# A change to a kernel

A Trainium2 kernel in Tile. Each change is traced through the code before it is run; then its result is given, and at the end why.

## The inputs

From the reference program:

~~~python
D_MODEL = 1024
BATCH = 1
SEQ = 512
DEPTH = 1
DEC_BATCH = 8
DEC_SEQ = 1
PAST_LEN = 2048
PAGE_SIZE = 128
RET_DK = 256
RET_HEADS = D_MODEL // RET_DK
RET_DV = 2 * RET_DK
RET_QK = RET_HEADS * RET_DK
RET_V = RET_HEADS * RET_DV
RET_CHUNK = 128
ROPE_BASE = 10000.0
ATT_GROUPS = ((128, 1), (512, 4), (2048, 16))
N_GROUPS = len(ATT_GROUPS)
ATT_HPG = 4
ATT_HD = 128
ATT_HEADS = N_GROUPS * ATT_HPG
ATT_W = ATT_HEADS * ATT_HD
ATT_OUT = ATT_HPG * ATT_HD
ATT_STREAM_WIN = 128
FFN_HIDDEN = -(-8 * D_MODEL // (3 * 256)) * 256
EPS = 1e-6
IN_WIDTHS = (RET_QK, RET_QK, RET_V, RET_V, ATT_W, ATT_W, ATT_W, D_MODEL, D_MODEL)
IN_TOTAL = sum(IN_WIDTHS)
IN_SPLIT_IDX = tuple(int(c) for c in np.cumsum(IN_WIDTHS)[:-1])
kernel_name = "retnet_longnet_gated_hybrid"
_drawn_inputs = setup_inputs
def setup_inputs(seed: int = 0) -> dict:
    key = jax.random.key(seed)
    ks = jax.random.split(key, 16)
    nrm = jax.random.normal
    f32 = jnp.float32
    return {
        "x_prompt": nrm(ks[0], (BATCH, SEQ, D_MODEL), f32),
        "x_sample": nrm(ks[1], (DEC_BATCH, DEC_SEQ, D_MODEL), f32),
        "state_ret": 0.1 * nrm(ks[2], (DEPTH, DEC_BATCH, RET_HEADS, RET_DK, RET_DV), f32),
        "cache_kv_w128": nrm(ks[3], (DEPTH, DEC_BATCH, min(ATT_GROUPS[0][0], PAST_LEN), 2, ATT_HPG, ATT_HD), f32),
        "cache_kv_w512": nrm(ks[4], (DEPTH, DEC_BATCH, min(ATT_GROUPS[1][0], PAST_LEN), 2, ATT_HPG, ATT_HD), f32),
        "cache_kv_w2048": nrm(ks[5], (DEPTH, DEC_BATCH, min(ATT_GROUPS[2][0], PAST_LEN), 2, ATT_HPG, ATT_HD), f32),
        "ln1_g": 1.0 + 0.02 * nrm(ks[6], (DEPTH, D_MODEL), f32),
        "w_in": nrm(ks[7], (DEPTH, D_MODEL, IN_TOTAL), f32) * D_MODEL ** -0.5,
        "ret_gn_g": 1.0 + 0.02 * nrm(ks[8], (DEPTH, RET_V), f32),
        "w_pa": nrm(ks[9], (DEPTH, RET_V, D_MODEL), f32) * RET_V ** -0.5,
        "w_pb": nrm(ks[10], (DEPTH, ATT_OUT, D_MODEL), f32) * ATT_OUT ** -0.5,
        "w_o": nrm(ks[11], (DEPTH, D_MODEL, D_MODEL), f32) * D_MODEL ** -0.5,
        "ln2_g": 1.0 + 0.02 * nrm(ks[12], (DEPTH, D_MODEL), f32),
        "w_ffn_in": nrm(ks[13], (DEPTH, D_MODEL, 2 * FFN_HIDDEN), f32) * D_MODEL ** -0.5,
        "w_ffn_out": nrm(ks[14], (DEPTH, FFN_HIDDEN, D_MODEL), f32) * FFN_HIDDEN ** -0.5,
        "lnf_g": 1.0 + 0.02 * nrm(ks[15], (D_MODEL,), f32),
    }
def setup_inputs(seed=0):
    import zlib
    import numpy as np
    out = dict(_drawn_inputs(seed))
    spreads = {}
    factors = {'ret_gn_g': 8.0,
     'ln2_g': 4.059,
     'lnf_g': 8.016,
     'cache_kv_w128': 4.132,
     'cache_kv_w512': 4.227,
     'cache_kv_w2048': 4.32}
    for name, (base, spread) in spreads.items():
        noise = np.random.default_rng([zlib.crc32(name.encode()), seed]).standard_normal(out[name].shape)
        drawn = base * np.exp(spread * noise) if base else spread * noise
        out[name] = __import__('jax').numpy.asarray(drawn.astype(out[name].dtype))
    for name, factor in factors.items():
        out[name] = (out[name] * factor).astype(out[name].dtype)
    return out
~~~

## The kernel

This version passes the check below. Parts that the changes do not touch are left out, as marked.

~~~python
from collections import deque
from contextlib import ExitStack
import concourse.bass as bass
import concourse.tile as tile
from concourse import mybir
from concourse._compat import with_exitstack
F32 = mybir.dt.float32
F32R = mybir.dt.float32r
AF = mybir.ActivationFunctionType
ALU = mybir.AluOpType
AX = mybir.AxisListType
PSUM = bass.MemoryType.PSUM
DRAM = bass.MemoryType.DRAM
EPS = 1e-6
T, NS, C, D = 512, 8, 520, 1024
HF, HT = 260, 256
RH, DK, DV = 4, 256, 512
AH, HD = 4, 128
DILS = (1, 4, 16)
NFF = 22
NSUB = 194
GAMMA = [1.0 - 2.0 ** (-5.0 - h) for h in range(RH)]
# ... lines 23 to 28 left out
):
# ... lines 30 to 33 left out
    V, A, G_, PE, SP = nc.vector, nc.scalar, nc.gpsimd, nc.tensor, nc.sync
    cpool = ctx.enter_context(tc.tile_pool(name="cpool", bufs=1))
    wpool = ctx.enter_context(tc.tile_pool(name="wpool", bufs=3))
    bpool = ctx.enter_context(tc.tile_pool(name="bpool", bufs=1))
    dpool = ctx.enter_context(tc.tile_pool(name="dpool", bufs=1, space=DRAM))
    pmain = ctx.enter_context(tc.tile_pool(name="pmain", bufs=2, space=PSUM))
    pside = ctx.enter_context(tc.tile_pool(name="pside", bufs=3, space=PSUM))
    ctx.enter_context(tc.manual_schedule())
    def open_pool(name, side):
        return tc.alloc_tile_pool(name=name, bufs=1, side=side, reuse_waits="tile")
    def halves(ap):
        return ap.rearrange("p (f c) -> p f c", f=2)
    def tokv(ap):
        return halves(ap)[:, :, :HT]
    def smpv(ap):
        return halves(ap)[:, :, HT:HF]
    def tcol(t):
        return t + (4 if t >= HT else 0)
    def f32(ap):
        return ap.bitcast(F32)
    rp = open_pool("rp", "right")
    vec = cpool.tile([128, 40], F32, name="vec")
    warm = cpool.tile([128, 1], F32, name="warm")
# ... lines 57 to 59 left out
    om = rp.tile([128, NS, 32], F32, name="om")
    G_.memset(om, 0.0)
    G_.memset(om.rearrange("p b m -> p (b m)")[:, ::33], 1.0)
    xa = rp.tile([128, 4, C], F32, tag="g", name="xa")
    xb = [rp.tile([128, C], F32, tag="st", bufs=8, name=f"xb{i}") for i in range(4)]
    xraw = [xa[:, k, :] for k in range(4)] + xb
    cst = cpool.tile([128, 276], F32, name="cst")
# ... lines 67 to 75 left out
    delayed = []
    def later(n, fn):
        delayed.append([n, fn])
    def run_delayed(all_=False):
        for e in list(delayed):
            e[0] -= 1
            if all_ or e[0] <= 0:
                delayed.remove(e)
                e[1]()
    def step(name):
        q = tracks[name]
        while q:
            try:
                next(q[0])
                return
            except StopIteration:
                q.popleft()
    def pump():
        run_delayed()
        for name in pattern[tick[0] % len(pattern)]:
            step(name)
        tick[0] += 1
    def drain(name=None, all_=True):
        for nm in (name,) if name else ("P", "S"):
            while tracks[nm]:
                run_delayed()
                step(nm)
        if not name:
            run_delayed(True)
    def push(name, gen):
        tracks[name].append(gen)
        return gen
    def finish(name, gen):
        while gen in tracks[name]:
            run_delayed()
            step(name)
    raw, split = {}, {}
    NRAW = 4
    def load_sub(s):
        if s < NSUB:
            raw[s] = wpool.tile([128, 1024], F32, tag="raw", bufs=NRAW, name=f"raw{s}")
            SP.dma_start(raw[s], wall[s])
    def split_sub(s):
        if s >= NSUB or s in split:
            return
        r = raw.pop(s)
        h = wpool.tile([128, 1024], F32R, tag="wh", name=f"wh{s}")
        l = wpool.tile([128, 1024], F32R, tag="wl", name=f"wl{s}")
        A.activation(h, r, AF.Copy)
        split[s] = (h, l)
        def low():
            V.tensor_tensor(l, r, f32(h), op=ALU.subtract)
            load_sub(s + NRAW)
        later(2, low)
    tr = rp.tile([128, 2, C], F32, name="tr")
    for s in range(2):
        raw[s] = wpool.tile([128, 1024], F32, tag="raw", bufs=NRAW, name=f"raw{s}")
# ... lines 133 to 147 left out
    def product(pm, n, k, nk, src, fs):
        h, l = split[n // 8]
        j = n % 8
        wh, wl = h[:, j * 128:(j + 1) * 128], l[:, j * 128:(j + 1) * 128]
        xh, xl = src(k)
        for w, x, first, last in ((wh, xh, k == 0, False), (wh, xl, False, False), (wl, xh, False, k == nk - 1)):
            for f in fs:
                PE.matmul(pm[:, f, :HF], w, x[:, f * HF:(f + 1) * HF], start=first, stop=last)
    def unit(nk, src, evac=None):
        pm = pmain.tile([128, 2, 512], F32, tag="pm", name="pm")
        for k in range(nk):
            n = pos[0]
            pos[0] += 1
            if n % 8 == 0:
                for s in range(3):
                    split_sub(n // 8 + s)
            product(pm, n, k, nk, src, (0, 1))
            pump()
        if evac:
            evac(pm[:, :, :HF])
        return pm[:, :, :HF]
    def sbank(name="sp"):
        return pside.tile([128, 512], F32, tag="s", name=name)
    def abank(name="acc"):
        return pside.tile([128, 512], F32, tag="acc", bufs=1, name=name)
    def pe_T(out, in_, n=128):
        PE.transpose(out, in_, ident[:n, :n])
    BL = 65
    def rstd_rows(pool, ssq, rows, ncol, n, tag):
        v = pool.tile([128, 8], F32, tag=tag + "v", bufs=2, name="v")
        V.tensor_scalar(v[:rows, :ncol], ssq, 1.0 / n, EPS, op0=ALU.mult, op1=ALU.add)
        r = pool.tile([128, 8], F32, tag=tag + "r", bufs=2, name="r")
        G_.tensor_tensor(r[:rows, :ncol], v[:rows, :ncol], mhalf[:rows].to_broadcast([rows, ncol]), op=ALU.pow)
        return r
    def bcast_cols(out, r, rows, ncol):
        for j in range(ncol):
            PE.matmul(out[:, j, :], r[:rows, j:j + 1].to_broadcast([rows, 128]), ident[:rows, :rows],
                      start=True, stop=True)
    X0 = bpool.tile([128, 16, C], F32R, tag="bg", name="X0")
    X = bpool.tile([128, 16, C], F32R, tag="bx", name="X")
    def tmp(name="t"):
        return rp.tile([128, C], F32, tag="t", bufs=6, name=name)
    sp = sbank("warmup")
    for i in range(5):
        PE.matmul(sp[:, :256], om[:, :4, :].rearrange("p b m -> p (b m)"), om.rearrange("p b m -> p (b m)"), start=True,
                  stop=True)
    def x0_split(k):
        A.activation(X0[:, k, :], xraw[k], AF.Copy, scale=g1v[:, k:k + 1])
        V.scalar_tensor_tensor(X0[:, 8 + k, :], xraw[k], g1v[:, k:k + 1], f32(X0[:, k, :]), op0=ALU.mult,
                               op1=ALU.subtract)
    for s in range(2):
        split[s] = tuple(wpool.tile([128, 1024], F32R, tag=t, name=f"{t}{s}") for t in ("wh", "wl"))
    def w_split(s, i):
        q = slice(512 * i, 512 * i + 512)
        (h, l), r = split[s], raw[s]
        A.activation(h[:, q], r[:, q], AF.Copy)
        V.tensor_tensor(l[:, q], r[:, q], f32(h[:, q]), op=ALU.subtract)
    for i in range(2):
        if i:
# ... lines 207 to 216 left out
    rs1 = rp.tile([128, C], F32, tag="rs", name="rs1")
    sqa = rp.tile([128, 2, C], F32, tag="kth", name="sqa")
# ... lines 219 to 223 left out
    def gen_norm1():
        for _ in range(13):
# ... lines 226 to 229 left out
        for k in range(5, 8):
            sqs.append(tmp("sq"))
            A.activation(sqs[-1], xraw[k], AF.Square)
        yield
        for sq in sqs + [sqa[:, 0, :]]:
            V.tensor_tensor(ss, ss, sq, op=ALU.add)
        for _ in range(9):
            yield
        sp = sbank()
        for j in range(8):
            PE.matmul(sp[:BL, j:j + 1], ss[:, BL * j:BL * j + BL], ones1, start=True, stop=True)
        yield
        r = rstd_rows(rp, sp[:BL, :8], BL, 8, D, "n1")
        for _ in range(6):
            yield
        sps = (sbank(), sbank())
        for f in range(2):
            bcast_cols(sps[f][:, :HF].rearrange("p (j c) -> p j c", c=BL), r[:, 4 * f:4 * f + 4], BL, 4)
        yield
        for f in range(2):
            V.tensor_copy(rs1[:, f * HF:(f + 1) * HF], sps[f][:, :HF])
    def norm_rot(tens, which):
        for t, rv in ((tens[which], tokv(rs1)), (tens[which + "s"], smpv(rs1))):
            for i in range(2):
                G_.tensor_tensor(halves(t[:, i, :]), halves(t[:, i, :]), rv, op=ALU.mult)
    def gen_xnorm():
        def parts(k, xn):
            A.activation(X[:, k, :], xn, AF.Copy)
            later(2, lambda: V.tensor_tensor(X[:, 8 + k, :], xn, f32(X[:, k, :]), op=ALU.subtract))
        last = None
        for k in range(9):
            if k < 8:
                xn = tmp("xn")
                A.activation(xn, xraw[k], AF.Copy, scale=g1v[:, k:k + 1])
                G_.tensor_tensor(xn, xn, rs1, op=ALU.mult)
                yield
            if k:
                parts(k - 1, last)
                yield
            last = xn
    def x0src(k):
        return X0[:, k, :], X0[:, 8 + k, :]
    def xsrc(k):
        return X[:, k, :], X[:, 8 + k, :]
    SCO = (0, 512, 896, 1152)
    scs = [rp.tile([128, 1408], F32R, name=f"sc{i}") for i in range(2)]
    for i in range(2):
        G_.memset(f32(scs[i][:, 1152:1280]), 0.0)
    rd = [dpool.tile([1, T], F32, name=f"rd{h}") for h in range(RH)]
    vd = [dpool.tile([8, DV], F32, name=f"vd{h}") for h in range(RH)]
    for h in range(RH):
        Dt = rp.tile([128, T], F32, tag="Dt", bufs=1, name="Dt")
        A.dma_start(Dt, dmat[:, h, :])
        tens = {}
        def rot(which):
            st = {}
            cosv, sinv = halves(tr[:, 0, :]), halves(tr[:, 1, :])
            def ev0(pm):
                a, b = tmp("ra"), tmp("rb")
                V.tensor_tensor(halves(a), pm, cosv, op=ALU.mult)
                V.tensor_tensor(halves(b), pm, sinv, op=ALU.mult)
                st["a"], st["b"] = a, b
            def ev1(pm):
                a, b = st["a"], st["b"]
                full = rp.tile([128, 2, T], F32, tag=which + "T", name=which + "T")
                smp = rp.tile([128, 2, NS], F32, tag=which + "s", bufs=2, name=which + "s")
                c = tmp("rc")
                V.tensor_tensor(halves(c), pm, sinv, op=ALU.mult)
                d = tmp("rd")
                V.tensor_tensor(halves(d), pm, cosv, op=ALU.mult)
                for i, (u, w, op) in enumerate(((a, c, ALU.subtract), (b, d, ALU.add))):
                    V.tensor_tensor(halves(full[:, i, :]), tokv(u), tokv(w), op=op)
                    V.tensor_tensor(halves(smp[:, i, :]), smpv(u), smpv(w), op=op)
                if which == "k":
                    V.tensor_scalar(smp, smp, DK ** -0.5, None, op0=ALU.mult)
                tens[which], tens[which + "s"] = full, smp
            return ev0, ev1
        def gen_scores(h, tens, Dt):
            kt = [rp.tile([128, 4, DK], F32R, tag="kt" + i, name="kt" + i) for i in "hl"]
            tens["kt"] = kt
            q, k = tens["q"], tens["k"]
            for _ in range(3 if h else 8):
                yield
            for jb in range(4):
                n = T - 128 * jb
                sp = sbank()
                for dt in range(2):
                    PE.matmul(sp[:, :n], k[:, dt, jb * 128:(jb + 1) * 128], q[:, dt, jb * 128:], start=dt == 0,
                              stop=dt == 1)
                yield
                t = tmp("sc")
                o = SCO[jb] + (128 if jb == 3 else 0)
                hi, lo = scs[0][:, o:o + n], scs[1][:, o:o + n]
                V.tensor_tensor(t[:, :n], sp[:, :n], Dt[:, :n], op=ALU.mult)
                A.activation(hi, t[:, :n], AF.Copy)
                later(2, lambda hi=hi, lo=lo, t=t, n=n: V.tensor_tensor(lo, t[:, :n], f32(hi), op=ALU.subtract))
            for jp in range(2):
                sp = sbank()
                for i in range(2):
                    for dt in range(2):
                        jb = 2 * jp + i
                        pe_T(sp[:, i * 256 + dt * 128:i * 256 + dt * 128 + 128], k[:, dt, jb * 128:(jb + 1) * 128])
                yield
                for i in range(2):
                    jb = 2 * jp + i
                    A.activation(kt[0][:, jb, :], sp[:, i * 256:(i + 1) * 256], AF.Copy, scale=kdec[:, h, jb:jb + 1])
                yield
                for i in range(2):
                    jb = 2 * jp + i
                    V.scalar_tensor_tensor(kt[1][:, jb, :], sp[:, i * 256:(i + 1) * 256], kdec[:, h, jb:jb + 1],
                                           f32(kt[0][:, jb, :]), op0=ALU.mult, op1=ALU.subtract)
        def gen_vT(h, c, vT, tens):
            yield
            sp = sbank()
            for jb in range(4):
                pe_T(sp[:, jb * 128:(jb + 1) * 128], vT[:, tcol(128 * jb):tcol(128 * jb) + 128])
            yield
            spv = sp.rearrange("p (j c) -> p j c", j=4)
            hi, lo = (v[:, :, c * 128:(c + 1) * 128] for v in tens["v"])
            A.activation(hi, spv, AF.Copy)
            yield
            V.tensor_tensor(lo, spv, f32(hi), op=ALU.subtract)
        def gen_out(h, tens):
            v, kt = tens["v"], tens["kt"]
            three = ((0, 0), (0, 1), (1, 0))
            acc = rp.tile([128, T], F32, tag="rs", name="ssa")
            for c in range(4):
                sp = sbank()
                for jb in range(4):
                    i0 = min(jb * 128, HT)
                    for x, y in three:
                        PE.matmul(sp[:, i0:], v[x][:, jb, c * 128:(c + 1) * 128], scs[y][:, SCO[jb]:SCO[jb] + T - i0],
                                  start=jb == 0 and x == y, stop=jb == 3 and x == 1)
                    if jb == 0:
                        yield
                yield
                A.activation(tokv(GT[:, 4 * h + c, :]), halves(sp), AF.Copy)
                if c == 0:
                    A.activation(acc, sp, AF.Square)
                else:
                    sq = tmp("sq")
                    A.activation(sq[:, :T], sp, AF.Square)
                    later(2, lambda sq=sq: G_.tensor_tensor(acc, acc, sq[:, :T], op=ALU.add))
            for dt in range(2):
                sp = sbank()
                for jb in range(4):
                    for x, y in three:
                        PE.matmul(sp, kt[x][:, jb, dt * 128:(dt + 1) * 128], v[y][:, jb, :], start=jb == 0 and x == y,
                                  stop=jb == 3 and x == 1)
                    if jb % 2:
                        yield
                sf = tmp("sf")
                A.activation(sf[:, :DV], sp, AF.Copy)
                yield
                later(2, lambda sf=sf, dt=dt: SP.dma_start(s_p[0, 0, h, dt * 128:(dt + 1) * 128, :], sf[:, :DV]))
            sp = sbank()
            for j in range(4):
                PE.matmul(sp[:, j:j + 1], acc[:, j * 128:(j + 1) * 128], ones1, start=True, stop=True)
            yield
            r = rstd_rows(rp, sp[:, :4], 128, 4, DV, "gn")
            rs = rp.tile([128, T], F32, tag="rs", name="rs")
            yield
            SP.dma_start(rd[h].rearrange("o (j p) -> p (o j)", p=128), r[:, :4])
            SP.dma_start(rs, rd[h].to_broadcast([128, T]))
            for _ in range(4):
                yield
            for c in range(4):
                o = tokv(GT[:, 4 * h + c, :])
                V.scalar_tensor_tensor(o, o, gnv[:, 4 * h + c:4 * h + c + 1], halves(rs), op0=ALU.mult, op1=ALU.mult)
                yield
                G_.tensor_tensor(o, o, tokv(tens["g"][:, c, :]), op=ALU.mult)
                yield
        def gen_sample(h, tens):
            qs, ks, vs = tens["qs"], tens["ks"], tens["vs"]
            sp = sbank()
            for c in range(4):
                pe_T(sp[:NS, c * 128:(c + 1) * 128], vs[:, c, :])
            yield
            vrow = tmp("vrow")
            V.tensor_copy(vrow[:NS, :DV], sp[:NS, :])
            vbs, sts = {}, {}
            def load_state(i):
                if i < 2 * NS:
                    sts[i] = rp.tile([128, DV], F32, tag="st", bufs=8, name="st")
                    SP.dma_start(sts[i], state[0, i // 2, h, i % 2 * 128:i % 2 * 128 + 128, :])
            def load_v(b):
                if b < NS:
                    vbs[b] = rp.tile([128, DV], F32, tag="vb", bufs=2, name="vb")
                    SP.dma_start(vbs[b], vd[h][b:b + 1, :].to_broadcast([128, DV]))
            kvs = {}
            def outer(i):
                if i < 2 * NS:
                    b, dt = divmod(i, 2)
                    kvs[i] = tmp("kv")
                    A.activation(kvs[i][:, :DV], vbs[b], AF.Copy, scale=ks[:, dt, b:b + 1])
            ys = {}
            def store(i):
                SP.dma_start(s_s[0, i // 2, h, i % 2 * 128:i % 2 * 128 + 128, :], sts[i])
                later(6, lambda: load_state(i + 8))
            def first(i):
                b = i // 2
                ys[b] = rp.tile([128, DV], F32, tag="y", bufs=4, name="y")
                A.activation(ys[b], sts[i], AF.Copy, scale=qs[:, 0, b:b + 1])
                later(2, lambda: store(i))
            def second(i):
                b = i // 2
                V.scalar_tensor_tensor(ys[b], sts[i], qs[:, 1, b:b + 1], ys[b], op0=ALU.mult, op1=ALU.add)
                later(2, lambda: store(i))
            for i in range(2):
                load_state(i)
            yield
            SP.dma_start(vd[h], vrow[:NS, :DV])
            load_v(0)
            load_v(1)
            for i in range(2, 8):
                load_state(i)
            acc = abank("oacc")
            for _ in range(6):
                yield
            outer(0)
            yield
            for i in range(2 * NS):
                b, dt = divmod(i, 2)
                outer(i + 1)
                V.scalar_tensor_tensor(sts[i], sts[i], GAMMA[h], kvs.pop(i)[:, :DV], op0=ALU.mult, op1=ALU.add)
                if dt:
                    load_v(b + 2)
                later(1, lambda i=i, f=second if dt else first: f(i))
                yield
                if i % 8 == 7:
                    yield
                    yield
                    for bb in range(b - 3, b + 1):
                        j = bb % 4
                        PE.matmul(acc[32 * j:32 * j + 32, :], om[:, bb, :], ys[bb], start=b == 3, stop=b == NS - 1,
                                  tile_position=(0, 32 * j), skip_group_check=True)
                    yield
            oa = tmp("oa")
            V.tensor_copy(oa[:, :DV], acc)
            yield
            sp = sbank()
            for c in range(4):
                PE.matmul(sp[:, c * 8:(c + 1) * 8], oa[:, c * 128:(c + 1) * 128], bones[:, :NS], start=True, stop=True)
            yield
            os_ = rp.tile([128, 2, 32], F32, tag="os", name="os")
            V.tensor_copy(os_[:, 0, :], sp[:, :32])
            V.tensor_tensor(os_[:, 1, :], os_[:, 0, :], os_[:, 0, :], op=ALU.mult)
            yield
            sp = sbank()
            PE.matmul(sp[:, :32], ones1.to_broadcast([128, 128]), os_[:, 1, :], start=True, stop=True)
            yield
            ss = rp.tile([128, NS], F32, tag="ss", bufs=1, name="ss")
            V.tensor_reduce(ss, sp[:, :32].rearrange("p (c b) -> p b c", c=4), AX.X, ALU.add)
            r = rstd_rows(rp, ss, 128, NS, DV, "gs")
            yield
            yield
            for c in range(4):
                o = os_[:, 0, c * 8:(c + 1) * 8]
                V.scalar_tensor_tensor(o, o, gnv[:, 4 * h + c:4 * h + c + 1], r, op0=ALU.mult, op1=ALU.mult)
                V.tensor_tensor(smpv(GT[:, 4 * h + c, :]), o.rearrange("p (f b) -> p f b", f=2),
                                tens["gs"][:, c, :].rearrange("p (f b) -> p f b", f=2), op=ALU.mult)
                if c % 2:
                    yield
        src = x0src if h == 0 else xsrc
        for which in ("q", "k"):
            e0, e1 = rot(which)
            if h == 0 and which == "q":
                pattern[:] = ["P"]
                push("P", gen_norm1())
                pms = [pmain.tile([128, 2, 512], F32, tag="pm", name="pm") for _ in range(2)]
                for u, k in [(u, k) for k in range(4) for u in range(2)] + [(u, k) for u in range(2) for k in range(4, 8)]:
                    product(pms[u], 8 * u + k, k, 8, src, (0, 1))
                    if u and k == 4:
                        split_sub(2)
                    pump()
                    if k == 7:
                        (e0, e1)[u](pms[u][:, :, :HF])
                pos[0] = 16
            elif h == 0:
                unit(8, src, e0)
                p1 = unit(8, src)
                drain("P")
                e1(p1)
                norm_rot(tens, "q")
                norm_rot(tens, "k")
                push("S", gen_xnorm())
                pattern[:] = ["P", "S"]
            else:
                unit(8, src, e0)
                unit(8, src, e1)
        push("P", gen_scores(h, tens, Dt))
        tens["v"] = [rp.tile([128, 4, DV], F32R, tag="v" + i, bufs=1, name="v" + i) for i in "hl"]
        tens["vs"] = rp.tile([128, 4, NS], F32, tag="vs", bufs=2, name="vs")
        for c in range(4):
            def ev_v(pm, c=c):
                vT = tmp("vT")
                if h == 0:
                    V.tensor_tensor(halves(vT), pm, halves(rs1), op=ALU.mult)
                    V.tensor_copy(halves(tens["vs"][:, c, :]), smpv(vT))
                else:
                    A.activation(halves(vT), pm, AF.Copy)
                    V.tensor_copy(halves(tens["vs"][:, c, :]), pm[:, :, HT:HF])
                push("P", gen_vT(h, c, vT, tens))
            unit(8, src, ev_v)
        if h:
            finish("P", go)
        else:
            drain("S")
        if h == 0:
            GT = bpool.tile([128, 16, C], F32, tag="bg", name="GT")
        go = push("P", gen_out(h, tens))
        if h:
            finish("S", gs)
        gs = push("S", gen_sample(h, tens))
        tens["g"] = rp.tile([128, 4, C], F32, tag="g", bufs=1, name="g")
        tens["gs"] = rp.tile([128, 4, NS], F32, tag="gs", bufs=2, name="gs")
        for c in range(4):
            def ev_g(pm, c=c, tens=tens):
                g = tens["g"][:, c, :]
                A.activation(halves(g), pm, AF.Silu)
                later(1, lambda: V.tensor_copy(halves(tens["gs"][:, c, :]), smpv(g)))
            unit(8, xsrc, ev_g)
    sgp = [None, None]
    SG = {}
    GC = ((0, 1, 2), (3, 4, 5, 6, 7))
    def open_gates(i):
        sgp[i] = open_pool(f"sg{i}", "left")
        n = len(GC[i])
        t = sgp[i].tile([128, 2 * n, C], F32, name=f"SG{i}")
        for j, c in enumerate(GC[i]):
            SG[0, c], SG[1, c] = t[:, j, :], t[:, n + j, :]
    def gate(c, w):
        def ev_gate(pm, s=SG[w, c]):
            A.activation(halves(s), pm, AF.Tanh, scale=0.5)
            later(1, lambda: V.tensor_scalar(s, s, 0.5, 0.5, op0=ALU.mult, op1=ALU.add))
        unit(8, xsrc, ev_gate)
    open_gates(0)
    for c in GC[0]:
        for w in range(2):
            gate(c, w)
    drain()
    rp.release()
    olp = open_pool("olp", "left")
    OT = olp.tile([128, 2, AH, C], F32R, name="OT")
    sT = olp.tile([128, 3, 3, 128], F32, name="sT")
    V.memset(sT, 0.0)
    srow = olp.tile([128, 3, 2, 128], F32, name="srow")
    ap = open_pool("ap", "right")
    amk = ap.tile([128, 512], F32, name="amk")
    SP.dma_start(amk, amask)
    mask0 = amk[:, 0:256]
    masks = (None, amk[:, 256:384], amk[:, 384:512])
    d0 = [dpool.tile([T, 2], F32, name=f"d0{h}") for h in range(AH)]
    cd = [dpool.tile([1, 3 * T], F32, name=f"cd{h}") for h in range(AH)]
    qd = [dpool.tile([128, 128], F32, name=f"qd{g}") for g in range(3)]
    def gen_att(g, h, got, head):
        qT, kT, vT = got[0], got[1], got[2]
        vtok = ap.tile([128, 4, HD], F32, tag="vtok", bufs=2, name="vtok")
        ktok = ap.tile([128, 4, HD], F32, tag="ktok", bufs=2, name="ktok")
        stt = head["st0"] if g == 0 else head["st12"]
        o = 2 * (g - 1) if g else 0
        S = ap.tile([128, 4, 256 if g == 0 else 128], F32, tag=f"S{min(g, 1)}", bufs=1 if g == 0 else 2, name="S")
        ng = ap.tile([128, 4], F32, tag="ng", bufs=2, name="ng")
        yield
        yield
        if g == 0:
            for bp in range(2):
                sp = sbank()
                for i in range(2):
                    b = 2 * bp + i
                    lo = 128 if b == 0 else 0
                    PE.matmul(sp[:, i * 256 + lo:(i + 1) * 256], qT[:, b * 128:(b + 1) * 128],
                              kT[:, (b - 1) * 128 + lo:(b + 1) * 128], start=True, stop=True)
                yield
                for i in range(2):
                    b = 2 * bp + i
                    lo = 128 if b == 0 else 0
                    V.tensor_tensor_reduce(S[:, b, lo:], sp[:, i * 256 + lo:(i + 1) * 256], mask0[:, lo:], 1.0, -3e38,
                                           op0=ALU.add, op1=ALU.max, accum_out=stt[:, b, o:o + 1])
        else:
            sp = sbank()
            for b in range(4):
                PE.matmul(sp[:, b * 128:(b + 1) * 128], qT[:, b * 128:(b + 1) * 128], kT[:, b * 128:(b + 1) * 128],
                          start=True, stop=True)
            yield
# ... lines 615 to 618 left out
        for b in range(4):
            lo = 128 if g == 0 and b == 0 else 0
            A.activation(S[:, b, lo:], S[:, b, lo:], AF.Exp, bias=ng[:, b:b + 1], accum_out=stt[:, b, o + 1:o + 2])
        if g == 0:
            yield
        sp = sbank()
        for b in range(4):
            pe_T(sp[:, b * 128:(b + 1) * 128], vT[:, b * 128:(b + 1) * 128])
        yield
        A.activation(vtok, sp.rearrange("p (j c) -> p j c", j=4), AF.Copy)
        blks = (3,) if g == 0 else range(4)
        sp = sbank()
# ... lines 631 to 633 left out
        b0 = blks[0]
        A.activation(ktok[:, b0:, :], sp[:, b0 * 128:].rearrange("p (j c) -> p j c", c=128), AF.Copy)
        def kvout():
            for which, t in ((0, ktok), (1, vtok)):
                if g == 0:
                    SP.dma_start(kvps[g][0, 0, :, which, h, :], t[:, 3, :])
                else:
                    SP.dma_start(kvps[g][0, 0, :, which, h, :].rearrange("(i r) d -> i r d", r=4), t)
        later(3, kvout)
        parts = [(b, 128) for b in range(4)] + [(b, 0) for b in range(1, 4)] if g == 0 else [(b, 0) for b in range(4)]
        where = {}
        for i0 in range(0, len(parts), 4):
            sp = sbank()
            pt = ap.tile([128, 512], F32, tag="pt", bufs=3, name="pt")
            part = parts[i0:i0 + 4]
            for i, (b, lo) in enumerate(part):
                pe_T(sp[:, i * 128:(i + 1) * 128], S[:, b, lo:lo + 128])
                where[b, lo] = pt[:, i * 128:(i + 1) * 128]
            yield
            n = 128 * len(part)
            V.tensor_copy(pt[:, :n], sp[:, :n])
        yield
        sp = sbank()
        for b in range(4):
            src = [(b, 0, b)] if g else [(b, 128, b)] + ([(b, 0, b - 1)] if b else [])
            for i, (bb, lo, kb) in enumerate(src):
                PE.matmul(sp[:, b * 128:(b + 1) * 128], vtok[:, kb, :], where[bb, lo], start=i == 0, stop=i == len(src) - 1)
        yield
        A.activation(head["O"][:, g, :], sp, AF.Copy)
    def gen_combine(h, head, after):
        while after in tracks["P"]:
            yield
        st0, st12, O = head["st0"], head["st12"], head["O"]
        m0 = ap.tile([128, 4, 2], F32, tag="m0", name="m0")
# ... lines 668 to 670 left out
        for _ in range(4):
# ... lines 672 to 674 left out
        M = ap.tile([128, 4, 1], F32, tag="M", name="M")
        V.tensor_tensor(M, ms[0], ms[1], op=ALU.max)
        V.tensor_tensor(M, M, ms[2], op=ALU.max)
        E = ap.tile([128, 3, 4, 1], F32, tag="E", name="E")
        for g in range(3):
            V.tensor_tensor(E[:, g], ms[g], M, op=ALU.subtract)
        A.activation(E, E, AF.Exp)
        yield
        W = ap.tile([128, 3, 4, 1], F32, tag="W", name="W")
# ... lines 684 to 691 left out
        cb = ap.tile([128, 3, T], F32, tag="cb", name="cb")
        SP.dma_start(cd[h].rearrange("o (g p r) -> p (o g) r", g=3, r=4), E.rearrange("p g r o -> p g (r o)"))
        SP.dma_start(cb.rearrange("p g t -> p (g t)"), cd[h].to_broadcast([128, 3 * T]))
        for _ in range(4):
            yield
        def mod4(t):
            return t.rearrange("p (i r) -> p r i", r=4)
        def res(t):
            return t.rearrange("p (r i) -> p r i", r=4)
# ... lines 701 to 709 left out
        yield
        A.activation(tokv(OT[:, 0, h, :]), halves(t), AF.Copy)
        yield
        V.tensor_tensor(tokv(OT[:, 1, h, :]), halves(t), tokv(f32(OT[:, 0, h, :])), op=ALU.subtract)
        yield
    def gen_srow(g):
        sp = sbank()
# ... lines 717 to 719 left out
        qr = ap.tile([128, 128], F32, tag="qr", bufs=2, name="qr")
        A.activation(qr, sp[:, :128], AF.Copy)
        A.activation(srow[:, g].rearrange("p i c -> p (i c)"), sp[:, 128:384], AF.Copy)
        def out():
            SP.dma_start(qd[g], qr)
            for h in range(AH):
                SP.dma_start(kvss[g][0, :, 0, :, h, :], srow[32 * h:32 * h + 8, g])
        later(3, out)
        yield
    for h in range(AH):
        head = {"st0": ap.tile([128, 4, 2], F32, tag="st0", bufs=2, name="st0"),
                "st12": ap.tile([128, 4, 4], F32, tag="st12", bufs=2, name="st12"),
                "O": ap.tile([128, 3, T], F32, tag="O", bufs=2, name="O")}
        for g in range(3):
            got = {}
            def ev(pm, i, scale, g=g, h=h, got=got):
                t = ap.tile([128, T], F32, tag="qkv"[i] + "T", bufs=2, name="qkv"[i] + "T")
                if g == 0:
                    A.activation(halves(t), pm[:, :, :HT], AF.Copy, scale=scale)
                else:
                    A.activation(t.rearrange("p (r f i) -> p r f i", r=4, f=2),
                                 pm[:, :, :HT].rearrange("p f (i r) -> p r f i", r=4), AF.Copy, scale=scale)
                V.tensor_scalar(sT[:, g, i, 32 * h:32 * h + 8].rearrange("p (f c) -> p f c", f=2), pm[:, :, HT:HF], scale,
                                None, op0=ALU.mult)
                got[i] = t
            for i in range(3):
                unit(8, xsrc, lambda pm, i=i: ev(pm, i, HD ** -0.5 if i == 0 else 1.0))
            ga = push("P", gen_att(g, h, got, head))
        finish("S", gc) if h else None
# ... lines 749 to 758 left out
    GA = glp.tile([128, 16, C], F32R, name="GA")
    GS = {}
    def gsplit(k, t, i):
        GS[k] = (t[:, i, :], t[:, i + 1, :])
        A.activation(GS[k][0], GT[:, k, :], AF.Copy)
        later(1, lambda: V.tensor_tensor(GS[k][1], GT[:, k, :], f32(GS[k][0]), op=ALU.subtract))
    def gen_gsplit():
        for k in range(8):
            gsplit(k, GA, 2 * k)
            yield
# ... lines 769 to 772 left out
    def gen_satt(sa):
        Pm = sa.tile([128, 3, 1024], F32, name="Pm")
        G_.memset(Pm, 0.0)
        S = sa.tile([128, 3, 128], F32, name="Ss")
        G_.memset(S, 0.0)
        work = [(g, b) for g in range(3) for b in range(0, NS, 2)]
        area = bpool.tile([128, 16 * C], F32, tag="bg", name="area")
        def kvbuf(i, n=4):
            return area[:, i % n * 1024:i % n * 1024 + 1024].rearrange("p (u c) -> p u c", u=2)
        def qbuf(i):
            return area[:, 4096 + i % 3 * 1024:4096 + i % 3 * 1024 + 1024].rearrange("p (u c) -> p u c", u=2)
        pr = area[:, 7168:8192].rearrange("p (u c) -> p u c", u=2)
        def loadkv(i, which):
            if i < len(work):
                g, b = work[i]
                src = caches[g][0, b:b + 2, :, which, :, :].rearrange("b (j d) h e -> d j b (h e)", d=DILS[g])[0]
                SP.dma_start(kvbuf(i, 7 if which else 4), src)
        def loadq(i):
            if i < len(work):
                g, b = work[i]
                for u in range(2):
                    src = bass.AP(tensor=qd[g].tensor, offset=qd[g].offset + (b + u) * 128,
                                  ap=[[0, 128], [32 * 128, 4], [1, 128]])
                    SP.dma_start(qbuf(i)[:, u, :].rearrange("p (h e) -> p h e", h=4), src)
# ... lines 797 to 799 left out
        for _ in range(4):
            yield
        for i, (g, b) in enumerate(work):
            for u in range(2):
                for h in range(AH):
# ... lines 805 to 811 left out
        ps = sa.tile([128, 3, 128], F32, name="ps")
# ... lines 813 to 816 left out
        for _ in range(3):
            yield
        sp = sbank()
        for g in range(3):
            pe_T(sp[:, g * 128:(g + 1) * 128], S[:, g, :])
        for g in range(3):
            PE.matmul(sp[:, 384 + g:385 + g], ps[:, g, :], ones1, start=True, stop=True)
        yield
        mx = sa.tile([128, 4], F32, name="mx")
        V.tensor_reduce(mx[:, 0:1], sp[:, :387], AX.X, ALU.max, negate=True)
        Pr = sa.tile([128, 388], F32, name="Pr")
# ... lines 828 to 830 left out
        for _ in range(3):
            yield
        sp = sbank()
# ... lines 834 to 839 left out
        for _ in range(3):
            yield
        acc = abank("sacc")
        for i, (g, b) in enumerate(work):
            vt = kvbuf(i, 7)
            for u in range(2):
                for h in range(AH):
                    PE.matmul(acc[32 * h:32 * h + 32, :128], Pm[:, g, (b + u) * 128 + h * 32:(b + u) * 128 + h * 32 + 32],
                              vt[:, u, h * 128:(h + 1) * 128], start=i == 0 and u == 0,
                              stop=i == len(work) - 1 and u == 1, tile_position=(0, 32 * h), skip_group_check=True)
            yield
            loadkv(i + 7, 1)
        o = sa.tile([128, 128], F32, name="so")
# ... lines 853 to 857 left out
        sp = sbank()
# ... lines 859 to 861 left out
        for f in range(2):
            hi = OT[:, 0, :, f * HF + HT:(f + 1) * HF]
            A.activation(hi, sv[:, :, 4 * f:4 * f + 4], AF.Copy)
            V.tensor_tensor(OT[:, 1, :, f * HF + HT:(f + 1) * HF], sv[:, :, 4 * f:4 * f + 4], f32(hi), op=ALU.subtract)
        yield
    GB = bpool.tile([128, 16, C], F32R, tag="bx", name="GB")
# ... lines 868 to 872 left out
    for c in range(8):
        def ev_a(pm, c=c):
            s = halves(SG[0, c])
            V.tensor_tensor(s, s, pm, op=ALU.mult)
        if c == 6:
            pattern[:] = ["S", "S", ""]
        unit(16, lambda k: GS[k], ev_a)
    drain()
    M = bpool.tile([128, 16, C], F32R, tag="bg", name="M")
    for c in range(8):
        def ev_b(pm, c=c):
            s = halves(SG[1, c])
            V.tensor_tensor(s, s, pm, op=ALU.mult)
            G_.tensor_tensor(SG[0, c], SG[0, c], SG[1, c], op=ALU.add)
            later(3, lambda: A.activation(M[:, c, :], SG[0, c], AF.Copy))
            later(6, lambda: V.tensor_tensor(M[:, 8 + c, :], SG[0, c], f32(M[:, c, :]), op=ALU.subtract))
        unit(4, lambda k: (OT[:, 0, k, :], OT[:, 1, k, :]), ev_b)
    glp.release()
    sgp[1].release()
# ... lines 892 to 894 left out
    hT = hp.tile([128, 8, C], F32, name="hT")
    rs2 = hp.tile([128, C], F32, name="rs2")
    fp = open_pool("fp", "right")
    X2 = bpool.tile([128, 16, C], F32R, tag="bx", name="X2")
    acc2 = fp.tile([128, C], F32, name="acc2")
    xres = {}
    def ftmp(name):
        return fp.tile([128, C], F32, tag="t", bufs=6, name=name)
    def load_x(c):
        if c < 8:
            xres[c] = fp.tile([128, C], F32, tag="xr", bufs=2, name="xr")
            SP.dma_start(xres[c], xT[:, c, :])
    load_x(0)
    load_x(1)
    for c in range(8):
        def ev_o(pm, c=c):
# ... lines 911 to 913 left out
            V.tensor_scalar(x2, h, g2v[:, c:c + 1], None, op0=ALU.mult)
            A.activation(X2[:, c, :], x2, AF.Copy)
            later(2, lambda: V.tensor_tensor(X2[:, 8 + c, :], x2, f32(X2[:, c, :]), op=ALU.subtract))
            if c == 0:
                A.activation(acc2, h, AF.Square)
            else:
                sq = ftmp("sq2")
                A.activation(sq, h, AF.Square)
                later(3, lambda: V.tensor_tensor(acc2, acc2, sq, op=ALU.add))
            load_x(c + 2)
        unit(8, lambda k: (M[:, k, :], M[:, 8 + k, :]), ev_o)
    def gen_norm2():
        for _ in range(8):
            yield
        sp = sbank()
        for j in range(8):
            PE.matmul(sp[:BL, j:j + 1], acc2[:, BL * j:BL * j + BL], ones1, start=True, stop=True)
        yield
        r = rstd_rows(fp, sp[:BL, :8], BL, 8, D, "n2")
# ... lines 933 to 942 left out
    U = [None] * (2 * NFF)
    UA = bpool.tile([128, 16, C], F32R, tag="bg", name="UA")
    UB = fp.tile([128, 28, C], F32R, name="UB")
    for i in range(2 * NFF):
        U[i] = UA[:, i, :] if i < 16 else UB[:, i - 16, :]
    for i in range(NFF):
        s = {}
        def ev_fa(pm, s=s):
            t = ftmp("fa")
            V.tensor_tensor(halves(t), pm, halves(rs2), op=ALU.mult)
            A.activation(t, t, AF.Silu)
            s["a"] = t
        def ev_fb(pm, i=i, s=s):
            t = ftmp("fb")
            V.tensor_tensor(halves(t), pm, halves(rs2), op=ALU.mult)
            V.tensor_tensor(t, t, s["a"], op=ALU.mult)
            A.activation(U[i], t, AF.Copy)
            later(2, lambda: V.tensor_tensor(U[NFF + i], t, f32(U[i]), op=ALU.subtract))
        pa = unit(8, lambda k: (X2[:, k, :], X2[:, 8 + k, :]), ev_fa if i else None)
        pb = unit(8, lambda k: (X2[:, k, :], X2[:, 8 + k, :]), ev_fb if i else None)
        if i == 0:
            drain("P")
            ev_fa(pa)
            ev_fb(pb)
    yt = bpool.tile([128, 4, D], F32, tag="bx", name="yt")
    ys = fp.tile([4, 2, D], F32, name="ys")
    gb = fp.tile([128, D], F32, name="gb")
    SP.dma_start(gb, lnf.to_broadcast([128, D]))
    ssp = fp.tile([128, 4, 8], F32, name="ssp")
    sss = fp.tile([4, 2, 8], F32, name="sss")
    def fin_T(c, f):
        h = hT[:, c, :]
        sp, sp2 = sbank(), sbank()
        for j in range(2):
            o = f * HF + 128 * j
            pe_T(sp[:, j * 128:(j + 1) * 128], h[:, o:o + 128])
        pe_T(sp2[:4, :128], h[:, f * HF + HT:(f + 1) * HF])
        return sp, sp2
    def fin_sq(c, f, sp, sp2):
        for j in range(2):
            junk = ftmp("junk")
            A.activation(junk[:, :128], sp[:, j * 128:(j + 1) * 128], AF.Square, accum_out=ssp[:, 2 * f + j, c:c + 1])
        junk = ftmp("junk")
        A.activation(junk[:4, :128], sp2[:4, :128], AF.Square, accum_out=sss[:, f, c:c + 1])
    def fin_g(c, f, sp, sp2):
        cs = slice(c * 128, (c + 1) * 128)
        V.tensor_tensor(yt[:, 2 * f:2 * f + 2, cs], sp[:, :256].rearrange("p (j c) -> p j c", j=2),
                        gb[:, cs][:, None, :].to_broadcast([128, 2, 128]), op=ALU.mult)
        V.tensor_tensor(ys[:, f, cs], sp2[:4, :128], gb[:4, cs], op=ALU.mult)
    def gen_final(c):
        for _ in range(5):
# ... lines 994 to 1004 left out
    def fin_out(f, sp, sp2):
        fin_sq(7, f, sp, sp2)
        s = fp.tile([128, 4], F32, tag="fs", bufs=2, name="fs")
# ... lines 1008 to 1012 left out
        for i in range(2):
            cs = slice(512 * i, 512 * i + 512)
            for j in (2 * f, 2 * f + 1):
                if j % 2:
                    A.activation(yt[:, j, cs], yt[:, j, cs], AF.Copy, scale=r[:, 1:2])
                else:
                    V.tensor_scalar(yt[:, j, cs], yt[:, j, cs], r[:, 0:1], None, op0=ALU.mult)
# ... lines 1020 to 1022 left out
    def usrc(k):
        return U[k], U[NFF + k]
    def ev_f(pm, c, f=None):
        fs = slice(None) if f is None else slice(f, f + 1)
        h = halves(hT[:, c, :])[:, fs]
        V.tensor_tensor(h, pm[:, fs], h, op=ALU.add)
    pattern[:] = ["P"]
    for c in range(7):
        unit(NFF, usrc, lambda pm, c=c: ev_f(pm, c))
        push("P", gen_final(c))
    base = pos[0]
    for s in range(base // 8, NSUB):
        split_sub(s)
    for f in range(2):
        pm = pmain.tile([128, 2, 512], F32, tag="pm", name="pm")
# ... lines 1038 to 1050 left out
_OUTS = [(1, 512, 1024), (8, 1, 1024), (1, 1, 4, 256, 512), (1, 8, 4, 256, 512),
         (1, 1, 128, 2, 4, 128), (1, 8, 1, 2, 4, 128), (1, 1, 512, 2, 4, 128), (1, 8, 1, 2, 4, 128),
         (1, 1, 512, 2, 4, 128), (1, 8, 1, 2, 4, 128)]
def _constants(np):
    t = np.arange(T)
    pos = np.concatenate([t[:HT], np.full(4, 2048), t[HT:], np.full(4, 2048)]).astype(np.float32)
    half = DK // 2
    inv = np.power(np.float32(10000.0), -np.arange(half, dtype=np.float32) / np.float32(half)).astype(np.float32)
    ang = (pos[None, :] * inv[:, None]).astype(np.float32).astype(np.float64)
# ... lines 1060 to 1063 left out
    for h in range(RH):
        diff = t[None, :] - p[:, None]
        dmat[:, h] = np.where(diff >= 0, GAMMA[h] ** np.maximum(diff, 0), 0.0) * DK ** -0.5
        for j in range(4):
            kdec[:, h, j] = GAMMA[h] ** (T - 1 - (128 * j + p)) * DK ** -0.5
    neg = -1e30
    jj = np.arange(256)
# ... lines 1071 to 1078 left out
def _tiles(w):
    k, n = w.shape
    return w.reshape(k // 128, 128, n // 128, 128).transpose(2, 0, 1, 3)
def _layout(np, i):
# ... lines 1083 to 1101 left out
    xp, xs = f["x_prompt"][0], f["x_sample"][:, 0]
    x = np.concatenate([xp[:HT], xs[:4], xp[HT:], xs[4:]])
    xT = np.ascontiguousarray(x.reshape(C, 8, 128).transpose(2, 1, 0))
    vecs = np.ascontiguousarray(np.concatenate([f["ln1_g"][0].reshape(8, 128).T, f["ln2_g"][0].reshape(8, 128).T,
# ... lines 1106 to 1110 left out
def kernel(**inputs):
    import numpy as np
    import concourse.bacc as bacc
    from concourse.bass_utils import run_bass_kernel_spmd
    arrays = _layout(np, inputs)
    nc = bacc.Bacc("TRN2", target_bir_lowering=False, num_devices=1, dynamic_dma_scratch_size=1024)
    args = [nc.dram_tensor(n, a.shape, mybir.dt.from_np(a.dtype), kind="ExternalInput").ap() for n, a in arrays.items()]
    args += [nc.dram_tensor(f"out{i}", s, F32, kind="ExternalOutput").ap() for i, s in enumerate(_OUTS)]
    with tile.TileContext(nc) as tc:
        tile_hybrid_layer(tc, *args)
    r = run_bass_kernel_spmd(nc, [arrays], core_ids=[0])
    return tuple(r.results[0][f"out{i}"] for i in range(len(_OUTS)))
~~~

## The check

Each version is built for the chip and then run in the instruction-level simulator with its race detector on. The run must end, and the outputs must be finite and agree with the reference within bounds. A version can fail by a data race, a semaphore race, a deadlock, NaN or inf, wrong values, a read of memory that it has not written, or a refusal by the build. The simulator fills memory that was never written with NaN and refuses most reads of bytes that still belong to an earlier tile. Tile gives a tile its slot at its first write; tiles of one tag take their slots in the order in which the code first writes them, while other ready work may be reordered; a deadlock over slots is found when the kernel is built.

## Change 1, to the kernel above

~~~diff
--- before.py
+++ after.py
@@ -305,24 +305,38 @@
                 tens[which], tens[which + "s"] = full, smp
             return ev0, ev1
         def gen_scores(h, tens, Dt):
-            kt = [rp.tile([128, 4, DK], F32R, tag="kt" + i, name="kt" + i) for i in "hl"]
-            tens["kt"] = kt
             q, k = tens["q"], tens["k"]
-            for _ in range(3 if h else 8):
+            if h:
+                qg = rp.tile([128, 4, C], F32R, tag="g", bufs=1, name="qg")
+                q3 = (qg[:, 0:2, :T], qg[:, 2:4, :T])
+                k3 = [rp.tile([128, 2, T], F32R, tag="kt" + i, name="k" + i) for i in "hl"]
+                for x, (hi, lo) in ((q, q3), (k, k3)):
+                    A.activation(hi, x, AF.Copy)
+                    later(3, lambda x=x, hi=hi, lo=lo: V.tensor_tensor(lo, x, f32(hi), op=ALU.subtract))
+                    yield
+                ops = [(k3[0], q3[0]), (k3[0], q3[1]), (k3[1], q3[0])]
+            else:
+                ops = [(k, q)]
+            for _ in range(6):
                 yield
             for jb in range(4):
                 n = T - 128 * jb
                 sp = sbank()
-                for dt in range(2):
-                    PE.matmul(sp[:, :n], k[:, dt, jb * 128:(jb + 1) * 128], q[:, dt, jb * 128:], start=dt == 0,
-                              stop=dt == 1)
-                yield
+                i0 = min(jb * 128, HT) if h else jb * 128
+                mm = [(dt, x, y) for dt in range(2) for x, y in ops]
+                for i, (dt, x, y) in enumerate(mm):
+                    PE.matmul(sp[:, :T - i0], x[:, dt, jb * 128:(jb + 1) * 128], y[:, dt, i0:], start=i == 0,
+                              stop=i == len(mm) - 1)
+                yield
+                sp = sp[:, jb * 128 - i0:]
                 t = tmp("sc")
                 o = SCO[jb] + (128 if jb == 3 else 0)
                 hi, lo = scs[0][:, o:o + n], scs[1][:, o:o + n]
                 V.tensor_tensor(t[:, :n], sp[:, :n], Dt[:, :n], op=ALU.mult)
                 A.activation(hi, t[:, :n], AF.Copy)
                 later(2, lambda hi=hi, lo=lo, t=t, n=n: V.tensor_tensor(lo, t[:, :n], f32(hi), op=ALU.subtract))
+            kt = [rp.tile([128, 4, DK], F32R, tag="kt" + i, name="kt" + i) for i in "hl"]
+            tens["kt"] = kt
             for jp in range(2):
                 sp = sbank()
                 for i in range(2):
~~~

### Trace

1. The hunk, in order.
 - `kt` moves from the top of `gen_scores` to after the `jb` loop (tags `kth`, `ktl`, one slot each).
 - For h > 0, `qg` [128,4,520] F32R takes tag `g`, bufs=1. `k3` takes two [128,2,512] F32R tiles in `kth`/`ktl`. `q3` is two slices of `qg`. Hi parts are written by A, lo parts by V through `later(3, ...)`.
 - The initial yields become 2 + 6 for h > 0 and 6 for h = 0 (were 3 and 8).
 - Score matmuls: six per `jb` for h > 0, moving columns from `i0 = min(jb*128, 260)`→ with HT = 256, `i0` = 0, 128, 256, 256 for jb = 0..3. `sp` is then re-sliced.

2. Correction of a number in step 1: HT is 256, so the minimum is against 256 and the listed `i0` values hold. Shapes: jb = 3 writes `sp[:, :256]`, stationary `x[:, dt, 384:512]`, moving `y[:, dt, 256:512]`. The re-slice starts at 384-256 = 128, and `sp[:, :128]` gives queries 384..511. For jb = 0 the width is 512, exactly one bank. Start is on i = 0, stop on i = 5, all on the same columns. This closes.

3. Operands. `hi` is a 2-byte-free F32R tile written by an A copy, the same form as `A.activation(h, r, AF.Copy)`. `lo` is the V subtraction of `f32(hi)` from `x`; all operands are in SBUF from partition 0. Both matmul operands are F32R for h > 0 and both F32 for h = 0. Who writes lo before the matmuls? The two `later(3)` entries age by one on each pump. After the last hi there are a yield and six more, with alternating tracks about 14 pumps, so both lo writes are emitted before the call that emits jb = 0. Every byte the matmuls read is written.

4. Space. `qg` is 4*520*4 = 8320 bytes per partition, the same as `g`. `k3` is 4096, the same as `kt`, and `sqa` in `kth` is already 4160. Nothing grows.

5. Tag `kth`/`ktl`. Does `k3` of head h overwrite `kt` of head h-1 while `gen_out(h-1)` still needs it? `gen_out(h-1)` was pushed on track P before `gen_scores(h)`, and `step` serves `q[0]` only, so all its `kt` reads are emitted before. The new `kt` is first written after the jb = 3 matmuls in the same generator. `gen_out` fetches `tens["kt"]` only when its body starts, after `gen_scores` in the same queue. The order holds.

6. Tag `g`, older side. `qg` of head 1 replaces `tens["g"]` of head 0. Its last readers are `G_.tensor_tensor(o, o, tokv(tens["g"][:, c, :]))` in `gen_out(0)`, ahead in queue P. The `later(1)` copy to `gs` is long emitted. That side closes.

7. Tag `g`, newer side. `tens["g"]` of head 1 is first written on the main path by `A.activation(halves(g), pm, AF.Silu)` at the end of the first g unit. Is every read of `qg` emitted by then? This needs a count. `pattern[:] = ["P", "S"]` with `for name in pattern[tick[0] % len(pattern)]` steps one track per pump, so a unit(8) gives P four calls. `step` does not spend a call on a finished generator: it pops it and advances the next.

8. Calls needed, in yields: `gen_scores(0)` 6 + 4 + 4 = 14; four `gen_vT` at 3 = 12; `gen_out(0)` 8 (c loop) + 6 (dt loop) + 1 + 1 + 4 + 8 = 28. These are 54. In `gen_scores(1)` eight yields (2 + 6) precede the jb = 0 matmuls, so jb = 0 is emitted in its call 9, jb = 1 in call 10, jb = 2 in call 11, jb = 3 in call 12. The last read of `qg` is thus P call 66.

9. Calls given since `push("P", gen_scores(0))`, when `drain("P")` had emptied P: head 0 v units 16, head 0 g units 16, head 1 q and k units 8, head 1 v units 16. That is 56. After 54, `gen_out(0)` is exhausted and `gen_scores(1)` has had 2 calls: `qg` and `k3` hi are written. `finish("P", go)` then finds `go` gone. `drain("S")` and `finish("S", gs)` step only S. So no forced calls on P close the gap. The first g unit adds four: 60 calls, `gen_scores(1)` at call 6, with no score matmul emitted. Then `ev_g` for c = 0 runs.

10. What follows on the engines? The pool has one slot under `g`. The Silu write of the new `g` must wait until `qg` is released, and that needs the matmuls of P calls 63 to 66. `ctx.enter_context(tc.manual_schedule())` is in force; the emitted order is taken as the issue order. Those matmuls are placed: jb = 0 and 1 in calls 9 and 10, inside g unit c = 1; jb = 2 and 3 in calls 11 and 12, inside unit c = 2.

11. Can PE reach unit c = 2's matmuls with A blocked? `pmain` has bufs=2 with tag `pm`. Unit c = 0 holds one slot until its Silu evacuates it, c = 1 holds the other, and c = 2 needs c = 0's slot. The first product of c = 2 is emitted before P calls 11 and 12, because `product(...)` precedes `pump()`. PE is a stream whose matmuls run in program order per the Trainium skill's TensorE page. So: the A Silu waits for the release of `qg`; that release waits for PE's jb = 2, 3 matmuls; those stand behind the c = 2 products; those wait for `pm` of c = 0; and that waits for the same Silu. The cycle is closed.

12. Could the count be off by parity? Every unit has an even number of pumps, so P gets exactly half, and the shortfall is six calls. Before the change `gen_scores` held nothing under tag `g`, so its slower progress was harmless. An idle P would only lower the count further.

13. Remaining places. `kT` of head 1 is read by the transposes up to `gen_scores` call 16 at the latest; calls reach 18 by the end of head 1's g units, before head 2's `ev1`. The h = 0 path only shortens a wait, and dependencies still order its reads. `gen_norm1` and `gen_sample` are partly left out or on another track and do not add P calls in this window.

14. Weighing. Values, shapes, space and `kt` reuse hold. The reuse of the single `g` slot does not: new `g` is first written between `qg`'s write and `qg`'s reads, and the wait is circular through `pm`. It is met in head 1 on the emitted order, with no numerical result reached. The forecast is a deadlock over slots, likely found at build time; the remaining doubt is whether the scheduler could move the Silu behind the score matmuls.

Verdict before the run: it deadlocks (chance of passing: 5 in 100).

### Result

The version deadlocked.

~~~text
DeadlockException: Deadlock detected!
Tile g_2956 (needed by I-3043, InstActivation from kernel.py::563) is waiting for a slot of tag 'g' (without tag= or offset=, a tile's tag is its name) of pool 'rp' (bufs=1); all of that tag's slots are held by qg_2929.
Tile pm_3118 (needed by I-3122, InstMatmult from kernel.py::155) is waiting for a slot of tag 'pm' (without tag= or offset=, a tile's tag is its name) of pool 'pmain' (bufs=2); all of that tag's slots are held by pm_2958, pm_3044.
Tile raw39_3062 (needed by I-3063, InstDMACopy from kernel.py::117) is waiting for a slot of tag 'raw' of pool 'wpool' (bufs=4); all of that tag's slots are held by raw35_2777, raw36_2846, raw37_2908, raw38_2976.
If the tiles on a line above must be live at the same time, raise bufs= for their tag or give some of them another tag.
  line 1133, in kernel: with tile.TileContext(nc) as tc:
~~~

## Why change 1 failed

Another version passed the same check. Against the failing version:

~~~diff
--- before.py
+++ after.py
@@ -305,25 +305,25 @@
                 tens[which], tens[which + "s"] = full, smp
             return ev0, ev1
         def gen_scores(h, tens, Dt):
+            kt = [rp.tile([128, 4, DK], F32R, tag="kt" + i, name="kt" + i) for i in "hl"]
+            tens["kt"] = kt
             q, k = tens["q"], tens["k"]
-            if h:
-                qg = rp.tile([128, 4, C], F32R, tag="g", bufs=1, name="qg")
-                q3 = (qg[:, 0:2, :T], qg[:, 2:4, :T])
-                k3 = [rp.tile([128, 2, T], F32R, tag="kt" + i, name="k" + i) for i in "hl"]
-                for x, (hi, lo) in ((q, q3), (k, k3)):
-                    A.activation(hi, x, AF.Copy)
-                    later(3, lambda x=x, hi=hi, lo=lo: V.tensor_tensor(lo, x, f32(hi), op=ALU.subtract))
-                    yield
-                ops = [(k3[0], q3[0]), (k3[0], q3[1]), (k3[1], q3[0])]
-            else:
-                ops = [(k, q)]
-            for _ in range(6):
+            parts = []
+            for x, i in ((q, "h"), (k, "l")):
+                p = rp.tile([128, 4, T], F32R, tag="v" + i, bufs=1, name="p" + i)
+                hi, lo = p[:, 0:2, :], p[:, 2:4, :]
+                A.activation(hi, x, AF.Copy)
+                later(3, lambda x=x, hi=hi, lo=lo: V.tensor_tensor(lo, x, f32(hi), op=ALU.subtract))
+                parts.append((hi, lo))
+                yield
+            (qh, ql), (kh, kl) = parts
+            for _ in range(4 if h else 8):
                 yield
             for jb in range(4):
                 n = T - 128 * jb
                 sp = sbank()
-                i0 = min(jb * 128, HT) if h else jb * 128
-                mm = [(dt, x, y) for dt in range(2) for x, y in ops]
+                i0 = min(jb * 128, HT)
+                mm = [(dt, x, y) for dt in range(2) for x, y in ((kh, qh), (kh, ql), (kl, qh))]
                 for i, (dt, x, y) in enumerate(mm):
                     PE.matmul(sp[:, :T - i0], x[:, dt, jb * 128:(jb + 1) * 128], y[:, dt, i0:], start=i == 0,
                               stop=i == len(mm) - 1)
@@ -335,8 +335,7 @@
                 V.tensor_tensor(t[:, :n], sp[:, :n], Dt[:, :n], op=ALU.mult)
                 A.activation(hi, t[:, :n], AF.Copy)
                 later(2, lambda hi=hi, lo=lo, t=t, n=n: V.tensor_tensor(lo, t[:, :n], f32(hi), op=ALU.subtract))
-            kt = [rp.tile([128, 4, DK], F32R, tag="kt" + i, name="kt" + i) for i in "hl"]
-            tens["kt"] = kt
+            tens["v"] = [rp.tile([128, 4, DV], F32R, tag="v" + i, bufs=1, name="v" + i) for i in "hl"]
             for jp in range(2):
                 sp = sbank()
                 for i in range(2):
@@ -532,7 +531,6 @@
                 unit(8, src, e0)
                 unit(8, src, e1)
         push("P", gen_scores(h, tens, Dt))
-        tens["v"] = [rp.tile([128, 4, DV], F32R, tag="v" + i, bufs=1, name="v" + i) for i in "hl"]
         tens["vs"] = rp.tile([128, 4, NS], F32, tag="vs", bufs=2, name="vs")
         for c in range(4):
             def ev_v(pm, c=c):
~~~

`qg` takes the only slot of tag `"g"`. The next `g` is first written by `A.activation(halves(g), pm, AF.Silu)`, on the main path, while the reads of `qg` sit in a track P generator.

A head has 12 units, and each `unit(8)` gives P four calls. From `push("P", gen_scores(0))` to the end of head 2's v units P gets 112 calls. The generators through `gen_out(1)` use 54 + 16 + 12 + 28 = 110. So `gen_scores(2)` has written `qg` and `k3` hi in two calls, and has had six when the first Silu is emitted. Its score matmuls come in calls 9 to 12, the last two behind products of unit c = 2.

That unit needs a `pm` slot. The slots are held by pm_2958 and pm_3044 (likely c = 0 and c = 1), and c = 0's slot is freed only by the Silu, I-3043, which waits for qg_2929. The cycle closes. The raw39 line fits head 2: with subtiles 32 to 35 for its g units, `load_sub(39)` comes from `split_sub(35)` in unit 33. It is likely a consequence.

The code decides: one slot, and a later tile's write emitted before the reads. The repair puts the parts under `"v" + i` and creates `tens["v"]` after the score matmuls. `gen_vT`, its first writer, stands behind in queue P. This is a cure.

On a chip. The build stops while the instructions are being ordered, so no program exists and nothing reaches a chip.

The trace in hindsight. The forecast was right. Steps 7 to 11 hold the deciding mechanism, but in the wrong head.

Step 9 is false: "head 1 q and k units 8". Those are four units, 16 calls, so 64 calls precede head 1's g units, not 56. The first Silu comes after call 68, and the last read of `qg` is at call 66, so head 1 gets through. Step 9's "gen_scores(1) has had 2 calls" should read 10, and step 10's placement fails with it: in head 1, jb = 0 and 1 fall in v unit c = 3, and jb = 2 and 3 in g unit c = 0, before the first Silu. Head 2 meets it: 116 calls against a last read at 122.

Step 12's "the shortfall is six calls" is true of head 2 only; head 1 has two to spare. Step 14's "met in head 1" is false. Step 13's "calls reach 18" should read 26 for head 1, of which `gen_scores(1)` needs 16 yields; 18 fits head 2.

The result settles step 14's doubt about moving the Silu.

To carry over. When a generator on a side track borrows a single-slot tag whose next tile is written on the main path, count the track's calls for every head, since lag can close the cycle in a later head than the first.
